# A change to a kernel

A Trainium2 kernel in raw Bass. Each change is traced through the code before it is run; then its result is given, and at the end why.

## The inputs

From the reference program:

~~~python
D_MODEL = 2048
BATCH = 1
SEQ = 1024
DEPTH = 1
DEC_BATCH = 8
DEC_SEQ = 1
PAST_LEN = 1024
PAGE_SIZE = 128
N_META = 16
POOL_WINDOWS = (2, 4, 8, 16)
N_POOL_GROUPS = len(POOL_WINDOWS)
POOL_W = D_MODEL // 2
POOL_GROUP = POOL_W // N_POOL_GROUPS
POOL_PAD = max(POOL_WINDOWS) - 1
ATTN_W = D_MODEL // 2
HEAD_DIM = 128
N_HEADS = ATTN_W // HEAD_DIM
N_KV_HEADS = 2
GQA_GROUP = N_HEADS // N_KV_HEADS
N_IDX_HEADS = 16
IDX_DIM = 64
TOPK_MAX = 256
Q_BLOCK = 128
D_MIX = POOL_W + ATTN_W
SPLIT_WIDTHS = (POOL_W, POOL_W, N_HEADS * HEAD_DIM, N_KV_HEADS * HEAD_DIM, N_KV_HEADS * HEAD_DIM,
                ATTN_W, N_IDX_HEADS * IDX_DIM, IDX_DIM, N_IDX_HEADS)
D_IN_PROJ = sum(SPLIT_WIDTHS)
RMS_EPS = 1e-6
kernel_name = 'hymba_pool_dsa_alibi_step'
_drawn_inputs = setup_inputs
def setup_inputs(seed: int = 0) -> dict:
    key = jax.random.key(seed)
    ks = jax.random.split(key, 14)
    n_pages = PAST_LEN // PAGE_SIZE
    n_used = DEC_BATCH * n_pages
    n_phys = n_used + max(1, n_used // 4)
    nrm = jax.random.normal
    page_table = jax.random.permutation(ks[0], n_phys)[:n_used].reshape(DEC_BATCH, n_pages).astype(jnp.int32)
    return {
        'x_prompt': nrm(ks[1], (BATCH, SEQ, D_MODEL), jnp.float32),
        'x_sample': nrm(ks[2], (DEC_BATCH, DEC_SEQ, D_MODEL), jnp.float32),
        'cache_k': nrm(ks[3], (DEPTH, n_phys, PAGE_SIZE, N_KV_HEADS, HEAD_DIM), jnp.float32),
        'cache_v': nrm(ks[4], (DEPTH, n_phys, PAGE_SIZE, N_KV_HEADS, HEAD_DIM), jnp.float32),
        'cache_idx_k': nrm(ks[5], (DEPTH, n_phys, PAGE_SIZE, IDX_DIM), jnp.float32),
        'state_pool': nrm(ks[6], (DEPTH, DEC_BATCH, POOL_PAD, POOL_W), jnp.float32),
        'page_table': page_table,
        'meta_tokens': nrm(ks[7], (N_META, D_MODEL), jnp.float32),
        'norm_g': 1.0 + 0.1 * nrm(ks[8], (DEPTH, D_MODEL), jnp.float32),
        'w_in': nrm(ks[9], (DEPTH, D_MODEL, D_IN_PROJ), jnp.float32) * D_MODEL ** -0.5,
        'w_pool': nrm(ks[10], (DEPTH, N_POOL_GROUPS, POOL_GROUP, POOL_GROUP), jnp.float32) * POOL_GROUP ** -0.5,
        'pool_scale': 1.0 + 0.1 * nrm(ks[11], (DEPTH, POOL_W), jnp.float32),
        'w_out': nrm(ks[12], (DEPTH, D_MIX, D_MODEL), jnp.float32) * D_MIX ** -0.5,
        'final_norm_g': 1.0 + 0.1 * nrm(ks[13], (D_MODEL,), jnp.float32),
    }
def setup_inputs(seed=0):
    import zlib
    import numpy as np
    out = dict(_drawn_inputs(seed))
    spreads = {}
    factors = {}
    for name, (base, spread) in spreads.items():
        noise = np.random.default_rng([zlib.crc32(name.encode()), seed]).standard_normal(out[name].shape)
        drawn = base * np.exp(spread * noise) if base else spread * noise
        out[name] = jnp.asarray(drawn.astype(out[name].dtype))
    for name, factor in factors.items():
        out[name] = (out[name] * factor).astype(out[name].dtype)
    return out
~~~

## The kernel

This version passes the check below. Parts that the changes do not touch are left out, as marked.

~~~python
from contextlib import ExitStack
import concourse.bass as bass
import numpy as np
from concourse import mybir
F32 = mybir.dt.float32
F32R = mybir.dt.float32r
I32 = mybir.dt.int32
ALU = mybir.AluOpType
ACT = mybir.ActivationFunctionType
AX = mybir.AxisListType
D = 2048
META, SEQ, NSAMP = 16, 1024, 8
L = META + SEQ
T = L + NSAMP
NTILE = -(-T // 128)
TAIL = L - 128 * (NTILE - 1)
POOLW, GROUP, PAD = 1024, 256, 15
HEADS, KVH, HD = 8, 2, 128
# ... lines 19 to 26 left out
KT = D // 128
HALF = KT // 2
NMAIN = C_QI // 128
NQI = IH * ID // 128
NOUT = D // 128
CHUNKS = [(0, 350), (350, 350), (700, T - 700)]
BANK = 512
# ... lines 34 to 45 left out
def keys_of(i):
    return min(128 * (i + 1), L)
# ... lines 48 to 70 left out
def build(nc, io):
# ... lines 72 to 78 left out
    def x_parts(i):
        if i == 0:
            return [(0, META, meta[:, :]), (META, 128 - META, xp[0, 0:128 - META, :])]
        lo = 128 * i - META
        if i < NTILE - 1:
            return [(0, 128, xp[0, lo:lo + 128, :])]
        return [(0, TAIL, xp[0, lo:SEQ, :]), (TAIL, NSAMP, xs_[:, 0, :])]
    X_PARTS = [len(x_parts(i)) for i in range(NTILE)]
    with ExitStack() as top:
        def sem(name):
            return top.enter_context(nc.semaphore(name))
        def sb(name, shape, dt=F32, ctx=top):
            return ctx.enter_context(nc.sbuf_tensor(name, shape, dt))
        ps = top.enter_context(nc.psum_tensor("ps", [128, 8, BANK], F32))
        psf = ps[:, :, :].rearrange("p b c -> p (b c)")
# ... lines 94 to 96 left out
        wraw = sb("wraw", [128, 4, HALF, 128])
        whi = sb("whi", [128, 2, HALF, 128], F32R)
        wlo = sb("wlo", [128, 2, HALF, 128], F32R)
        with ExitStack() as c1:
            opart = sb("opart", [128, HALF, 2, T], F32R, c1)
# ... lines 102 to 112 left out
            with ExitStack() as c2:
                oattn = sb("oattn", [128, HALF, 2, T], F32R, c2)
        with ExitStack() as c1:
            fh = sb("fh", [128, 2, 3, D], F32, c1)
# ... lines 117 to 120 left out
        with ExitStack() as c1:
# ... lines 122 to 125 left out
            khi0 = sb("khi0", [128, 2, HALF, ID + IH], F32R, c1)
            klo0 = sb("klo0", [128, 2, HALF, ID + IH], F32R, c1)
        stage = sb("stage", [128, 2, T])
        score = sb("score", [128, sum(keys_of(i) for i in TOPK_TILES)])
# ... lines 130 to 183 left out
        SOFF = {i: sum(keys_of(j) for j in TOPK_TILES if j < i) for i in TOPK_TILES}
# ... lines 185 to 193 left out
        orow1 = stage
        ring = stage[:, :, :].rearrange("p s t -> p (s t)")[:, 0:4 * BANK].rearrange("p (s c) -> p s c", c=BANK)
        def score_of(i):
            return score[:, SOFF[i]:SOFF[i] + keys_of(i)]
        S = {}
        for name in (
# ... lines 200 to 207 left out
                     "p_turned", "pt_copied", "amax", "aexp", "abias", "normed0", "normed1", "inverse", "dist_made",
# ... lines 209 to 213 left out
                     "lw_hi", "lw_lo", "o_kept", "o_mm", "oa_hi", "oa_lo", "op_hi", "op_lo", "ow_hi", "ow_lo",
# ... lines 215 to 218 left out
        block = top.enter_context(nc.Block())
        B_MAIN = 1 + NQI
        B_OUT = B_MAIN + NMAIN
# ... lines 222 to 231 left out
        def before(n):
            return max(m for m in range(n) if pair(m) == pair(n))
        def loads(n):
            return sum(pair(m) == pair(n) for m in range(n + 1))
        def load_half(q, n, s, src, width=128, add1=0, guard=True):
            p = pair(n)
            if guard:
                q.wait_ge(S["w_lo"], 2 * before(n) + s + 1 + 4 * add1)
            q.dma_start(wraw[:, 2 * p + s, :, 0:width],
                        src[s * HALF * 128:(s + 1) * HALF * 128, :].rearrange("(k p) n -> p k n", p=128)
                        ).then_inc(S[f"w_in{2 * p + s}"], 16)
        def load_block(q, n, src, width=128, i=None, guard=True):
            for s in range(2):
                load_half(q, n, s, src, width, 0 if i is None else i, guard)
        def split_hi(act, n, s, width=128, i=None, first=False):
# ... lines 247 to 252 left out
            nc.scalar.activation(hi[:, s, :, 0:width], wraw[:, 2 * p + s, :, 0:width],
                                 ACT.Copy).then_inc(S["w_hi"], 1)
# ... lines 255 to 261 left out
        def project(pe, n, width=128, i=None, first=False):
            add2, add4 = (0, 0) if i is None else (2 * i, 4 * i)
            if not first:
                pe.wait_ge(S["evac"], before(n) + 1 + add2)
            for s in range(2):
                pe.wait_ge(S["w_lo"], 2 * n + s + 1 + add4)
                for a in range(s * HALF, s * HALF + HALF):
                    last = step(n, a, width)
                last.then_inc(S["w_used"], 1)
        def step(n, a, width=128, chunks=range(len(CHUNKS))):
            s, k = divmod(a, HALF)
            hi, lo = (whi, wlo) if n else (khi0, klo0)
            for w, parts in ((hi, (ahi, alo)), (lo, (ahi,))):
                for m in parts:
                    for c in chunks:
                        t0, tn = CHUNKS[c]
                        last = nc.tensor.matmul(ps[0:width, 3 * pair(n) + c, 0:tn], w[:, s, k, 0:width],
                                                m[:, a, t0:t0 + tn],
# ... lines 280 to 290 left out
        IUNITS = [(i, h, k) for i in TOPK_TILES for h in range(2) for k in range(IH // 2)]
        QUNITS = [(i, h) for i in TOPK_TILES for h in range(2)]
        def steps_of(first, count):
            return [("step", n, a) for n in range(first, first + count) for a in range(KT)]
        def indexer_order():
            steps = steps_of(B_MAIN, NX1)
            order, early = steps[:HALF], steps[HALF:]
            done, cost = 0, [keys_of(i) + 200 for i, _, _ in IUNITS]
            for u in range(len(IUNITS)):
                order.append(("head", u))
                until = len(early) * sum(cost[:u + 1]) // sum(cost)
                order += early[done:until]
                done = until
            return order
        def samples_order():
            steps = steps_of(B_MAIN + NX1, NX - NX1)
            order, done = [], 0
            for count, what in ((8, ("turn", 0)), (2, ("logit", 0)), (3, ("turn", 1)), (2, ("logit", 1)),
                                (3, ("turn", 2)), (2, ("logit", 2)), (3, ("turn", 3)), (2, ("logit", 3)),
                                (4, ("sum", 0))):
                order += steps[done:done + count] + [what]
                done += count
            return order + steps[done:]
        def weights_at(n, a):
            return {HALF - 1: 0, KT - 1: 1}.get(a)
        def step_among(pe, n, a):
            if a == 0:
                pe.wait_ge(S["evac"], before(n) + 1)
            if a % HALF == 0:
                pe.wait_ge(S["w_lo"], 2 * n + a // HALF + 1)
            last = step(n, a)
            if a % HALF == HALF - 1:
# ... lines 323 to 338 left out
        def load_index_keys(q, j, half):
# ... lines 340 to 344 left out
            for b in range(2):
                for k, page in enumerate(page_ids(q, 2 * j + b, first, NPAGES // 2)):
                    q.dma_start(iload[:, j % 2, first + k, b, :], cik[0, bass.ds(page, 1), :, :].rearrange("o s d -> (o s) d")
                                ).then_inc(S[f"ik{half}_in{j % 2}"], 16)
        OUT_CHUNKS = [(0, 384), (384, 384), (768, T - 768)]
        PARTS = NOUT * len(OUT_CHUNKS)
# ... lines 351 to 363 left out
        def load_pages(q, src, b, i):
            for k, page in enumerate(page_ids(q, b)):
                q.dma_start(slot(i)[:, k, :], src[0, bass.ds(page, 1), :, :, :].rearrange("o s d e -> (o s) (d e)")
                            ).then_inc(S[f"page_in{i}"], 16)
        def load_keys(q, b):
            if b == 0:
                q.wait_ge(S["kv_out"], 16 * 6)
            if b == 1:
                q.wait_ge(S["abias"], 4 * KVH * 4)
            if b in (2, 3):
                q.wait_ge(S["pv_mm"], blocks_to(len(AUNITS)))
# ... lines 375 to 383 left out
        def evacuate(act, n, width=128, i=None, func=None, first=False, stored=True, scale=1.0):
# ... lines 385 to 389 left out
            f = func or ACT.Copy
            b = 3 * pair(n)
            nc.scalar.activation(stage[0:width, p, 0:700].rearrange("p (c t) -> p c t", c=2),
                                 ps[0:width, b:b + 2, 0:350], f, scale=scale)
            nc.scalar.activation(stage[0:width, p, 700:T], ps[0:width, b + 2, 0:T - 700],
                                 f, scale=scale).then_inc(S["evac"], 1)
        def store_block(act, n, dst, width=128, i=None):
            p = parity(n)
            add2 = 0 if i is None else 2 * i
            act.wait_ge(S["evac"], n + 1 + add2)
            act.dma_start(dst, stage[0:width, p, :]).then_inc(S[f"stored{p}"], 16)
        ATILES = [8, 7, 6, 5, 4, 3, 2, 1, 0]
        AUNITS = [(i, g) for i in ATILES for g in range(KVH)]
        NHEAD = 4 * len(AUNITS)
        LAG = 6
        def prob_of(u):
            return prob0 if u % 2 == 0 else prob1
        def back_blocks(k):
# ... lines 408 to 427 stand in the diff
                if waiting:
                    order.append(waiting)
# ... lines 430 to 466 stand in the diff
            return max(uses(n) for n in range(B_OUT) if parity(n) == p)
        def out_weights(q, m, first=False):
            if not first:
                q.wait_ge(S["ow_lo"], m - 1)
            q.dma_start(wraw[:, m % 2, :, :],
                        w_out[0, 0:POOLW, 128 * m:128 * m + 128].rearrange("(k p) n -> p k n", p=128)
                        ).then_inc(S[f"w_in{m % 2}"], 16)
        def late_weights(q, j):
            if j < 2:
                q.wait_ge(S["ow_lo"], NOUT - 1 + j)
            elif j < 4:
                q.wait_ge(S["sv_used"], 3)
            else:
                q.wait_ge(S["lw_lo"], j - 3)
            n = j % NOUT
            q.dma_start(wraw[:, j % 4, :, :],
                        w_out[0, POOLW:D, 128 * n:128 * n + 128].rearrange("(k p) n -> p k n", p=128)
                        ).then_inc(S[f"w_in{j % 4}"], 16)
        def out_hi(act, m):
            act.wait_ge(S[f"w_in{m % 2}"], 16 * (loaded_blocks(0) + m // 2 + 1))
            nc.scalar.activation(whi[:, m % 2, :, :], wraw[:, m % 2, :, :], ACT.Copy).then_inc(S["ow_hi"], 1)
# ... lines 488 to 491 left out
        def late_hi(act, j):
            act.wait_ge(S[f"w_in{j % 4}"], 16 * (loaded_blocks(j % 4 // 2) + (NOUT // 2 if j % 4 < 2 else 0) + j // 4 + 1))
            if j < 2:
                act.wait_ge(S["o_mm"], 3 * (NOUT - 1 + j))
            else:
                act.wait_ge(S["l_mm"], j - 1)
            nc.scalar.activation(whi[:, j % 2, :, :], wraw[:, j % 4, :, :], ACT.Copy).then_inc(S["lw_hi"], 1)
        def late_lo(dve, j):
            dve.wait_ge(S["lw_hi"], j + 1)
            nc.vector.tensor_tensor(wlo[:, j % 2, :, :], wraw[:, j % 4, :, :], whi[:, j % 2, :, :].bitcast(F32),
                                    ALU.subtract).then_inc(S["lw_lo"], 1)
        def fill_act(act, n, c, k):
            if k < HALF - 1:
                return
            t0, tn = OUT_CHUNKS[c]
            act.wait_ge(S["o_mm"], 3 * n + c + 1)
            if c == 0 and n < 2:
# ... lines 509 to 515 stand in the diff
                else:
                    late_hi(act, n + 2 - NOUT)
                act.wait_ge(S["o_kept"], 3 * n + 3)
                act.dma_start(part_d[128 * n:128 * n + 128, :], stage[:, n % 2, :]).then_inc(S[f"stored{n % 2}"], 16)
        def fill_dve(dve, n, c, k):
            if k == HALF - 1 and c == len(OUT_CHUNKS) - 1:
                if n + 2 < NOUT:
                    out_lo(dve, n + 2)
                else:
                    late_lo(dve, n + 2 - NOUT)
        def fill_sp(sp, n, c, k):
            if c == 0 and k == 0:
                if n + 2 < NOUT:
                    out_weights(sp, n + 2)
                else:
                    late_weights(sp, n + 2 - NOUT)
        def fill_pe(pe, n, c, k):
            t0, tn = OUT_CHUNKS[c]
            if c == 0 and k == 0:
                pe.wait_ge(S["ow_lo"], n + 1)
            if n == 0 and c == 0:
# ... lines 537 to 545 stand in the diff
        def score_bank(k, w):
            return 0 if k % 2 == 0 else 2048 - (w - 2 * BANK if w > 2 * BANK else 0)
        SAMPLE_BANKS = (0, 1, 2, 5)
        sout = skt[0:HEADS, :, :].rearrange("p a (j c) -> p (a j) c", c=BANK)
        def sample_out(b):
            return ps[0:HEADS, SAMPLE_BANKS[b // 2], 256 * (b % 2):256 * (b % 2) + 256]
        def blocks_to(u):
            return sum(i + 1 for i, _ in AUNITS[:u])
        def tiles_of(c):
            return [t for t in range(3 * c, 3 * c + 3)]
        def x_count(c):
            return sum(X_PARTS[c::3]) + sum(X_PARTS[3 * c:3 * c + 3])
        def dist_of(i):
            if i in SOFF:
                return score_of(i)
            return dist01[:, 128 * (i * (i + 1) // 2):128 * (i * (i + 1) // 2) + keys_of(i)]
        def page_ids(q, b, first=0, count=NPAGES):
            at = b * NPAGES + first
            _, ids = nc.values_load_multi_w_load_instructions(
                pages[0:1, at:at + count], engines=[q.engine], min_val=0, max_val=NPHYS - 1)
            return ids
        @block.sync
        def _(sp):
            sp.dma_start(cst[:, :], consts[:, 0:K_S]).then_inc(S["cst_in"], 16)
            sp.dma_start(pages[:, :], ptab.rearrange("(o b) k -> o (b k)", o=1)).then_inc(S["pages_in"], 16)
            for i in range(NTILE):
                if i >= 3:
                    sp.wait_ge(S["x_turned"], 4 * (i - 2))
                for r0, n, src in x_parts(i):
                    sp.dma_start(xt[r0:r0 + n, i % 3, :], src).then_inc(S[f"x_in{i % 3}"], 16)
# ... lines 576 to 672 left out
            def load_z(u):
                i, g = AUNITS[u]
# ... lines 675 to 691 left out
            def store_kv():
                sp.wait_ge(S["kvtok_kept0"], (NTILE + 1) // 2)
                sp.wait_ge(S["kvtok_kept1"], NTILE // 2)
                keys, values = io["new_k_prompt"][0, 0], io["new_v_prompt"][0, 0]
                sp.dma_start(keys[0:full].rearrange("(t p) g d -> p t (g d)", p=128), ktok[:, :, :]).then_inc(S["kv_out"], 16)
                sp.dma_start(keys[full:L].rearrange("t g d -> t (g d)"), ktail[0:TAIL, :]).then_inc(S["kv_out"], 16)
                sp.dma_start(io["new_k_sample"][0, :, 0].rearrange("b g d -> b (g d)"), ktail[TAIL:TAIL + NSAMP, :]
                             ).then_inc(S["kv_out"], 16)
                sp.dma_start(values[0:full].rearrange("(t p) g d -> p t (g d)", p=128), vtok[:, 0:NTILE - 1, :]
                             ).then_inc(S["kv_out"], 16)
                sp.dma_start(values[full:L].rearrange("t g d -> t (g d)"), vtok[0:TAIL, NTILE - 1, :]
# ... lines 703 to 705 left out
            for what, *x in prompt_order():
                if what == "operand" and x[0] + 2 < HALF:
                    load_operand(x[0] + 2)
                if what == "fill":
                    fill_sp(sp, *x)
                if what != "soft":
# ... lines 712 to 718 left out
                if v is not None:
                    i, g = AUNITS[v]
# ... lines 721 to 725 left out
                    if v + 2 < len(AUNITS):
# ... lines 727 to 729 left out
                if k == 63:
                    sp.wait_ge(S["abias"], 4 * KVH * 7)
# ... lines 732 to 736 left out
            for what, *x in sample_order():
                if what == "fill":
                    fill_sp(sp, *x)
                if what == "keys" and x[0] % (2 * KVH) == KVH and x[0] // KVH + 1 < NSAMP:
# ... lines 741 to 746 left out
            with nc.allow_non_contiguous_dma(reason="32-byte rows"):
                sp.wait_ge(S["sgated"], 1)
                sp.dma_start(mixt[POOLW:D, L:T].rearrange("(h p) t -> p h t", p=128), osamp[:, :, :]
                             ).then_inc(S["os_stored"], 16)
            sp.wait_ge(S["os_stored"], 16)
            for p in range(2):
                sp.wait_ge(S[f"o_stored{p}"], 16 * len(AUNITS[p::2]))
            for k in range(4):
                load_late_operand(k)
            for what, *x in last_order():
                if what == "fill":
                    fill_sp(sp, *x)
                if what == "operand" and x[0] + 4 < HALF:
                    load_late_operand(x[0] + 4)
            def load_part(j):
                c, n = divmod(j, NOUT)
                t0, tn = OUT_CHUNKS[c]
# ... lines 764 to 793 stand in the diff
                for q in range(4):
                    act.wait_ge(S["x_turned"], 4 * i + q + 1)
                    c = cols_of(i)
                    nc.scalar.activation(ahi[:, 4 * q:4 * q + 4, 128 * i:128 * i + c],
                                         ps[:, TBANKS[q], :].rearrange("p (k t) -> p k t", k=4)[:, :, 0:c],
                                         ACT.Copy).then_inc(S["a_hi"], 1)
            for i in range(NTILE):
                n = cols_of(i)
                act.wait_ge(S[f"x_in{i % 3}"], 16 * sum(X_PARTS[i % 3:i + 1:3]))
                if i:
                    act.wait_ge(S["x_sqrt"], i)
                nc.scalar.activation(xsq[0:n, :], xt[0:n, i % 3, :], ACT.Square,
                                     accum_out=nst[0:n, 0, i:i + 1]).then_inc(S["x_sq"], 1)
                act.wait_ge(S["x_rms"], i + 1)
                nc.scalar.activation(nst[0:n, 3, i:i + 1], nst[0:n, 2, i:i + 1], ACT.Sqrt).then_inc(S["x_sqrt"], 1)
                if i:
                    turned_hi(i - 1)
# ... lines 811 to 829 left out
            nc.scalar.activation(khi[:, :], relub[:, :], ACT.Copy).then_inc(S["ki_hi"], 1)
            def query_hi(n):
# ... lines 832 to 836 left out
                nc.scalar.activation(qst[:, n % 2, :, 0:c], qraw[:, :, 0:c], ACT.Copy).then_inc(S["q_hi"], 1)
            query_hi(0)
            act.wait_ge(S["ki_lo"], 1)
            for what, *x in indexer_order():
# ... lines 841 to 848 left out
                rows, w = rows_of(i), keys_of(i)
# ... lines 850 to 854 left out
            for what, *x in samples_order():
                if what == "step":
                    step_act(act, *x)
                if what == "turn":
# ... lines 859 to 862 left out
                    nc.scalar.activation(ikt[:, 0:PAST], psf[:, 3072:3072 + PAST], ACT.Copy).then_inc(S["ik_copied"], 1)
# ... lines 864 to 877 left out
            nc.scalar.activation(ulrow[:, :], psf[0:PAD + NSAMP, 3072:4096], ACT.Copy).then_inc(S["ul_kept"], 1)
            act.wait_ge(S["st_summed"], 1)
            nc.scalar.activation(sst[:, :, :], psf[:, 3072:3072 + 64].rearrange("p (c b) -> p c b", b=NSAMP),
                                 ACT.Copy).then_inc(S["st_kept"], 1)
# ... lines 882 to 884 left out
            def pool_group(g, i2, func, first=False, heads=None):
                for q in range(4):
# ... lines 887 to 892 left out
                    if q == 0:
# ... lines 894 to 897 left out
                        nc.scalar.activation(psg[:, :], psc[:, bass.ds(g * 2, 2)], ACT.Copy).then_inc(S["psg_kept"], 1)
# ... lines 899 to 905 left out
                for x in range(6):
                    m, c = divmod(x, 3)
                    t0, tn = CHUNKS[c]
                    act.wait_ge(S["p_mm"], g * 6 + x + 1)
                    nc.scalar.activation(pt[:, m, t0:t0 + tn], ps[:, 6 + x % 2, 0:tn], ACT.Identity,
                                         scale=psg[:, m:m + 1]).then_inc(S["p_scaled"], 1)
            groups = POOLW // GROUP
            pool_group(0, 0, ACT.Copy, first=True, heads=0)
            with act.Fori(1, 2) as g:
                pool_group(g, g * 2, ACT.Copy, heads=4)
            with act.Fori(2, groups - 1) as g:
                pool_group(g, g * 2, ACT.Copy)
            for q in range(4):
# ... lines 919 to 921 left out
                r0 = (n - B_MAIN) * 128
                store_block(act, n, proj[r0:r0 + 128, :])
# ... lines 924 to 934 left out
            for x in range(6):
                m, c = divmod(x, 3)
                t0, tn = CHUNKS[c]
                act.wait_ge(S["p_mm"], g * 6 + x + 1)
                nc.scalar.activation(pt[:, m, t0:t0 + tn], ps[:, 6 + x % 2, 0:tn], ACT.Identity,
                                     scale=psc[:, g * 2 + m:g * 2 + m + 1]).then_inc(S["p_scaled"], 1)
            for n in range(B_GRP + 4 * groups, B_OUT):
# ... lines 942 to 944 left out
                r0 = (n - B_MAIN) * 128
                store_block(act, n, proj[r0:r0 + 128, :])
# ... lines 947 to 950 left out
            nc.scalar.activation(akh[:, :, :], kin[:, :, 0:L], ACT.Copy).then_inc(S["ak_hi"], 1)
            def query_parts(s):
# ... lines 953 to 956 left out
                nc.scalar.activation(qh[:, s % 2, :, 0:c], qin[:, :, 0:c], ACT.Copy).then_inc(S["aq_hi"], 1)
            query_parts(0)
            nc.scalar.activation(knew[:, :, :], kin[:, :, L:T], ACT.Copy).then_inc(S["knew_kept"], 1)
            for i in range(0, NTILE, 2):
                n = cols_of(i)
                act.wait_ge(S["kv_turned"], i + 1)
                nc.scalar.activation(key_rows(i)[0:n, :], ps[0:n, i % 6, 0:KVH * HD], ACT.Copy)
                nc.scalar.activation(vtok[0:n, i, :], ps[0:n, i % 6, KVH * HD:2 * KVH * HD],
                                     ACT.Copy).then_inc(S["kvtok_kept0"], 1)
            out_hi(act, 0)
            out_hi(act, 1)
            def operand_hi(k):
                act.wait_ge(S[f"operand_in{k % 2}"], 16 * (k // 2 + 1))
                nc.scalar.activation(opart[:, k, 0, :], orow1[:, k % 2, :], ACT.Copy).then_inc(S["op_hi"], 1)
            for what, *x in prompt_order():
                if what == "operand":
                    operand_hi(*x)
                if what == "fill":
                    fill_act(act, *x)
                if what == "turn":
                    v, j, t = x
                    i = AUNITS[v][0]
# ... lines 979 to 983 left out
                    nc.scalar.activation(pts[0:kn, t % 2, 0:w], ps[0:kn, 6 + t % 2, 0:w], ACT.Copy
                                         ).then_inc(S["pt_copied"], 1)
                if what != "soft":
                    continue
                k = x[0]
                if k < NHEAD and k % (4 * KVH) == 4 * KVH - 3 and k // (4 * KVH) + 1 < NTILE:
                    query_parts(k // (4 * KVH) + 1)
                if 1 <= k <= NHEAD:
                    u, r = divmod(k - 1, 4)
                    n, w = rows_of(AUNITS[u][0]), keys_of(AUNITS[u][0])
                    act.wait_ge(S["amax"], k)
                    p = prob_of(u)[0:n, r, 0:w]
                    h = 4 * AUNITS[u][1] + r
                    nc.scalar.activation(p, p, ACT.Exp, bias=ast[0:n, 0, u % NPROB, r:r + 1], scale=slope(h),
                                         accum_out=ast[0:n, 1, u % NPROB, r:r + 1]).then_inc(S["aexp"], 1)
                if k % 2 and 3 <= k < NHEAD + 2:
                    u, r = divmod(k - 2, 4)
                    n, w = rows_of(AUNITS[u][0]), keys_of(AUNITS[u][0])
                    act.wait_ge(S["inverse"], (k - 1) // 2)
                    p = prob_of(u)[0:n, r, 0:w]
                    nc.scalar.activation(p, p, ACT.Copy, scale=ast[0:n, 2, u % NPROB, r:r + 1]).then_inc(S["normed1"], 1)
            for what, *x in sample_order():
                if what == "fill":
                    fill_act(act, *x)
                if what == "keys" and x[0] < NSAMP * KVH:
                    m = x[0]
                    act.wait_ge(S["sk_turned"], m + 1)
                    if m == 0:
                        act.wait_ge(S["p_turned"], blocks_to(len(AUNITS)))
                    if m >= 2:
                        act.wait_ge(S["sqk"], m - 1)
                    nc.scalar.activation(skt[:, m % 2, :], psf[:, 2048 + 1024 * (m % 2):3072 + 1024 * (m % 2)],
                                         ACT.Copy).then_inc(S["sk_copied"], 1)
                if what == "keys" and x[0] == NSAMP * KVH:
# ... lines 1018 to 1021 left out
                if what == "probs":
                    act.wait_ge(S["sp_turned"], 1)
                    for p in range(2):
                        act.wait_ge(S[f"o_stored{p}"], 16 * len(AUNITS[p::2]))
                    nc.scalar.activation(spt[:, 0:NPAGES, :], ps[:, 7, :].rearrange("p (j r) -> p j r", r=64), ACT.Copy)
                    nc.scalar.activation(spt[0:1, NPAGES, :], ps[0:1, 4, 0:64], ACT.Copy).then_inc(S["spt_copied"], 1)
                if what == "values" and x[0] % 2:
                    j = x[0] // 2
                    act.wait_ge(S["sv_used"], 2 * j + 2)
                    nc.scalar.activation(sout[:, j, :], ps[0:HEADS, SAMPLE_BANKS[j], :], ACT.Copy).then_inc(S["so_copied"], 1)
            def late_operand_hi(k):
                act.wait_ge(S["sv_used"], NSAMP)
                act.wait_ge(S[f"operand_in{k % 4}"], 16 * ((HALF // 2 if k % 4 < 2 else 0) + k // 4 + 1))
                nc.scalar.activation(oattn[:, k, 0, :], orow2[:, k % 4, :], ACT.Copy).then_inc(S["oa_hi"], 1)
            for what, *x in last_order():
                if what == "fill":
                    fill_act(act, *x)
                if what == "operand":
                    late_operand_hi(*x)
            def squares(t, c0, c1, row):
                c, n = t // 3, cols_of(t)
                done = t + (3 if c == 2 and c0 else 0)
                if done:
                    act.wait_ge(S["squared"], done)
                act.wait_ge(S["h_added"], NOUT * c + c1 // 128)
                nc.scalar.activation(sqj[0:n, c0:c1], fh[0:n, c % 2, t % 3, c0:c1], ACT.Square,
# ... lines 1048 to 1051 left out
            def store_y(i):
                act.wait_ge(S["f_done"], i + 1)
                for r0, n, _ in x_parts(i):
                    if i == 0 and r0 == 0:
                        continue
                    if i == NTILE - 1 and r0:
                        dst = io["y_sample"][:, 0, :]
                    else:
                        lo = 128 * i - META + r0
                        dst = io["y_prompt"][0, lo:lo + n, :]
                    act.dma_start(dst, fh[r0:r0 + n, i // 3 % 2, i % 3, :]).then_inc(S[f"y_out{min(i // 3, 1)}"], 16)
            EARLY_COLS = 12 * 128
            for j in range(PARTS):
                c, n = divmod(j, NOUT)
# ... lines 1066 to 1075 left out
            for t in tiles_of(2):
                squares(t, EARLY_COLS, D, 0)
            roots(2)
            for t in tiles_of(2):
# ... lines 1080 to 1083 left out
        @block.vector
        def _(dve):
# ... lines 1086 to 1091 left out
            def turned_lo(i):
                for q in range(4):
# ... lines 1094 to 1096 left out
                    nc.vector.tensor_tensor(alo[:, 4 * q:4 * q + 4, out],
                                            ps[:, TBANKS[q], :].rearrange("p (k t) -> p k t", k=4)[:, :, 0:c],
# ... lines 1099 to 1150 left out
            for what, *x in indexer_order():
# ... lines 1152 to 1164 left out
                nc.vector.scalar_tensor_tensor(out=out, in0=relu_of(u)[0:rows, 0:keys_of(i)],
# ... lines 1166 to 1175 left out
            def largest(count, tiles=TOPK_TILES):
                for m, t in enumerate(TOPK_TILES):
# ... lines 1178 to 1182 left out
                dve.wait_ge(S["maxed"], count)
            def take(count, tiles=TOPK_TILES):
                for m, t in enumerate(TOPK_TILES):
# ... lines 1186 to 1190 left out
                dve.wait_ge(S["taken"], count)
            early = 0
            for what, *x in samples_order():
                if what == "sum":
# ... lines 1195 to 1197 left out
                if what == "turn" and x[0] % 2 == 0:
# ... lines 1199 to 1213 left out
            for what, *x in samples_order():
                after = after or what == "sum"
# ... lines 1216 to 1221 left out
            blocks = B_OUT - first
            assert early + blocks == ROUNDS and blocks % 2 == 0
            with dve.Fori(0, blocks // 2) as i:
# ... lines 1225 to 1230 left out
            for t in TOPK_TILES:
# ... lines 1232 to 1234 left out
                chain(nc.vector.scalar_tensor_tensor(out=x, in0=x, scalar=cst[0:n, K_TQ + t:K_TQ + t + 1],
                                                     in1=spos[0:n, 0:keys_of(t)], op0=ALU.add, op1=ALU.add))
            for t in range(FIRST_TOPK):
                nc.vector.tensor_scalar(dist_of(t), spos[:, 0:keys_of(t)], cst[:, K_TQ + t:K_TQ + t + 1], None,
# ... lines 1239 to 1250 left out
            for i in range(1, NTILE, 2):
                n = cols_of(i)
                dve.wait_ge(S["kv_turned"], i + 1)
                nc.vector.tensor_copy(key_rows(i)[0:n, :], ps[0:n, i % 6, 0:KVH * HD])
                nc.vector.tensor_copy(vtok[0:n, i, :], ps[0:n, i % 6, KVH * HD:2 * KVH * HD]).then_inc(S["kvtok_kept1"], 1)
# ... lines 1256 to 1258 left out
            def operand_lo(k):
                dve.wait_ge(S["op_hi"], k + 1)
                nc.vector.tensor_tensor(opart[:, k, 1, :], orow1[:, k % 2, :], opart[:, k, 0, :].bitcast(F32),
                                        ALU.subtract).then_inc(S["op_lo"], 1)
            def normalize(u, r):
                i, g = AUNITS[u]
                n, w = rows_of(i), keys_of(i)
# ... lines 1266 to 1273 left out
            def gate(u):
                i, g = AUNITS[u]
# ... lines 1276 to 1282 left out
                nc.vector.tensor_tensor(osb[:, u % 2, :, 0:n],
                                        ps[:, 2, 0:4 * n].rearrange("p (h t) -> p h t", h=4),
                                        zin[:, u % 2, :, 0:n], ALU.mult).then_inc(S["gated"], 1)
            for what, *y in prompt_order():
                if what == "operand":
                    operand_lo(*y)
                if what == "fill":
                    fill_dve(dve, *y)
                if what != "soft":
                    continue
                k = y[0]
                if k < NHEAD:
                    u, r = divmod(k, 4)
                    i, g = AUNITS[u]
                    n, w = rows_of(i), keys_of(i)
# ... lines 1298 to 1303 left out
                    nc.vector.tensor_tensor_reduce(x, dist_of(i)[0:n, :], psf[0:n, o:o + w], 1.0, NEG_TAKEN, ALU.add,
                                                   ALU.max, peak).then_inc(S["abias"], 1)
                    dve.wait_ge(S["abias"], k + 1)
                    nc.vector.tensor_scalar(peak, peak, -slope(4 * g + r), None, ALU.mult).then_inc(S["amax"], 1)
                if 2 <= k < NHEAD + 2:
                    normalize(*divmod(k - 2, 4))
                if k < NHEAD and k % 8 == 6 and k // 8 + 1 < NTILE:
# ... lines 1311 to 1354 left out
            def join(j):
                t0, tn = OUT_CHUNKS[j // NOUT]
# ... lines 1357 to 1362 left out
            def add_residual(j):
# ... lines 1364 to 1366 left out
                if n == 0:
                    dve.wait_ge(S[f"x_in{c}"], 16 * x_count(c))
# ... lines 1369 to 1396 left out
            for p in range(2):
                dve.wait_ge(S[f"stored{p}"], 16 * (stored_blocks(p) + NOUT // 2))
# ... lines 1399 to 1414 left out
        def _(pe):
# ... lines 1416 to 1540 left out
            with pe.Fori(0, POOLW // GROUP) as g:
# ... lines 1542 to 1545 left out
                for x in range(6):
                    m, c = divmod(x, 3)
                    t0, tn = CHUNKS[c]
# ... lines 1549 to 1561 left out
            for i in range(NTILE):
# ... lines 1563 to 1569 left out
                for b in range(2 * KVH):
                    at = slice(128 * i, 128 * i + n)
                    src = kin[:, b, at] if b < KVH else vin[:, b - KVH, at] if i < NTILE - 1 else vtail[:, b - KVH, :]
# ... lines 1573 to 1578 left out
            def scores(k):
# ... lines 1580 to 1584 left out
                if k >= 2:
                    pe.wait_ge(S["abias"], k - 1)
# ... lines 1587 to 1594 left out
            def turn(v, j, t):
# ... lines 1596 to 1606 left out
            def weigh(v, j, t):
# ... lines 1608 to 1613 left out
                if j == 0 and v == 0:
                    pe.wait_ge(S["abias"], 7)
# ... lines 1616 to 1626 left out
            pe.wait_ge(S["abias"], NHEAD)
            pe.wait_ge(S["pt_copied"], blocks_to(len(AUNITS)))
            def sample_scores(m):
                if m < NSAMP * KVH:
# ... lines 1631 to 1633 left out
                    if m == 1:
                        pe.wait_ge(S["gated"], len(AUNITS))
# ... lines 1636 to 1658 left out
            def turn_probs():
# ... lines 1660 to 1662 left out
                nc.tensor.transpose(ps[0:1, 4, 0:64], sprob[:, PAST:PAST + 1], ident[0:64, 0:64]).then_inc(S["sp_turned"], 1)
# ... lines 1664 to 1706 left out
            for j in range(PARTS):
                t0, tn = OUT_CHUNKS[j // NOUT]
# ... lines 1709 to 1722 left out
        def _(pool):
# ... lines 1724 to 1728 left out
            for i in range(NTILE):
                n = cols_of(i)
                pool.wait_ge(S[f"x_in{i % 3}"], 16 * sum(X_PARTS[i % 3:i + 1:3]))
# ... lines 1732 to 1756 left out
            for g in range(POOLW // GROUP):
# ... lines 1758 to 1760 left out
                for c in range(2):
                    u = pu[:, c, :]
                    a, b = pt[:, 0, :], pt[:, 1, :]
                    src, dst, step = u, a, 1
                    while step < w:
                        nc.gpsimd.tensor_copy(dst[:, 0:step], src[:, 0:step])
                        chain(nc.gpsimd.tensor_tensor(dst[:, step:L], src[:, step:L], src[:, 0:L - step], ALU.add))
                        src, dst, step = dst, (b if dst is a else a), 2 * step
# ... lines 1769 to 1798 left out
def kernel(**inputs):
# ... lines 1800 to 1804 left out
    io = {n: nc.dram_tensor(n, a.shape, mybir.dt.from_np(a.dtype), kind="ExternalInput").ap()
          for n, a in arrays.items()}
    for n, shape in _OUTS:
        io[n] = nc.dram_tensor(n, shape, F32, kind="ExternalOutput").ap()
# ... lines 1809 to 1811 left out
~~~

## The check

Each version is built for the chip and then run in the instruction-level simulator with its race detector on. The run must end, and the outputs must be finite and agree with the reference within bounds. A version can fail by a data race, a semaphore race, a deadlock, NaN or inf, wrong values, a read of memory that it has not written, or a refusal by the build. The simulator fills memory that was never written with NaN and refuses most reads of bytes that still belong to an earlier tile. The race detector takes semaphore waits and drains, with what follows from them, as order. Queue order serves between TensorE's matmuls and transposes, except in the row-tile case below; on another engine it does not order a compute instruction's write after an earlier compute instruction's read, whatever the distance. It also counts as data races, when nothing orders them, two engines on one PSUM bank and 32-partition quadrant, reads included; two matmuls from different row tiles of one tiling mode into one bank and quadrant; and two Pool instructions in which different Q7 cores both read or both write the same 16 partitions, the cores being counted from each operand's start partition. A wait on an engine's compute instruction covers its earlier compute instructions. Most reads of SBUF or PSUM bytes last written under another tensor's name are refused, padding included.

## Change 1, to the kernel above

~~~diff
--- before.py
+++ after.py
@@ -408,20 +408,19 @@
             if k < LAG:
                 return []
             v, r = divmod(k - LAG, 4)
-            if v >= len(AUNITS) or r == 3:
+            if v >= len(AUNITS) or r >= 2:
                 return []
             i = AUNITS[v][0]
-            return [(v, j) for j in range(r * (i + 1) // 3, (r + 1) * (i + 1) // 3)]
+            return [(v, j) for j in range(r * (i + 1) // 2, (r + 1) * (i + 1) // 2)]
         def gated_at(k):
             v, r = divmod(k - LAG - 4, 4)
             return v if r == 0 and 0 <= v < len(AUNITS) else None
         LAST_K = NHEAD + LAG + 1
-        FILLS = [("fill", n, c, k) for n in range(NOUT) for c in range(len(OUT_CHUNKS)) for k in range(HALF)]
-        IN_PROMPT, IN_SAMPLES = 216, 96
+        FILLS = [[("fill", n, c, k) for k in range(HALF)] for n in range(NOUT) for c in range(len(OUT_CHUNKS))]
+        IN_PROMPT, IN_SAMPLES = 27, 12
         def prompt_order():
-            fills = FILLS[:IN_PROMPT]
-            first = 8
-            cost = [0 if k < first else 350 + (keys_of(AUNITS[k // 4][0]) if k < NHEAD else 100) for k in range(LAST_K)]
+            free = [k for k in range(HALF + 1, LAST_K) if not back_blocks(k)]
+            cost = [350 + (keys_of(AUNITS[k // 4][0]) if k < NHEAD else 100) for k in free]
             order, waiting, done, t = [], None, 0, 0
             for k in range(LAST_K):
                 order.append(("score", k))
@@ -430,37 +429,43 @@
                     waiting = None
                 if k < HALF:
                     order.append(("operand", k))
-                until = len(fills) * sum(cost[:k + 1]) // sum(cost)
                 blocks = back_blocks(k)
-                here, share = fills[done:until], max(1, len(blocks))
-                done = until
-                for x in range(share):
-                    if x < len(blocks):
-                        order.append(("turn", *blocks[x], t))
+                if not blocks:
+                    order.append(("soft", k))
+                for x, block in enumerate(blocks):
+                    order.append(("turn", *block, t))
                     if x == 0:
                         order.append(("soft", k))
-                    order += here[x * len(here) // share:(x + 1) * len(here) // share]
-                    if x < len(blocks):
-                        if waiting:
-                            order.append(waiting)
-                        waiting = ("weigh", *blocks[x], t)
-                        t += 1
-            assert not waiting
+                    if waiting:
+                        order.append(waiting)
+                    waiting = ("weigh", *block, t)
+                    t += 1
+                if k in free:
+                    until = IN_PROMPT * sum(cost[:free.index(k) + 1]) // sum(cost)
+                    for chunk in FILLS[done:until]:
+                        order += chunk
+                    done = until
+            assert not waiting and done == IN_PROMPT
             return order
         def sample_order():
-            fills = FILLS[IN_PROMPT:IN_PROMPT + IN_SAMPLES]
-            order, done = [], 0
-            for count, what in ([(3, ("keys", m)) for m in range(NSAMP * KVH + 1)] + [(17, ("probs", 0)), (4, ("copied", 0))]
-                                + [(3, ("values", b)) for b in range(NSAMP)]):
-                order += fills[done:done + count] + [what]
-                done += count
-            return order + fills[done:]
+            before = ([("keys", m) for m in (1, 4, 7, 10, 13, 16)] + [("probs", 0)] * 3 + [("copied", 0)]
+                      + [("values", b) for b in (3, 6)])
+            order, done = [], IN_PROMPT
+            for what in ([("keys", m) for m in range(NSAMP * KVH + 1)] + [("probs", 0), ("copied", 0)]
+                         + [("values", b) for b in range(NSAMP)]):
+                for _ in range(before.count(what)):
+                    order += FILLS[done]
+                    done += 1
+                order.append(what)
+            assert done == IN_PROMPT + IN_SAMPLES
+            return order
         def last_order():
-            fills = FILLS[IN_PROMPT + IN_SAMPLES:]
             order = []
-            for k in range(HALF):
-                order += [("operand", k)] + fills[k * len(fills) // HALF:(k + 1) * len(fills) // HALF]
+            for k, chunk in enumerate(FILLS[IN_PROMPT + IN_SAMPLES:]):
+                order += ([("operand", k)] if k < HALF else []) + chunk
             return order
+        def fill_bank(q):
+            return 7 if q >= IN_PROMPT + IN_SAMPLES and q % 2 else 3
         def loaded_blocks(p):
             return sum(pair(n) == p for n in range(B_OUT))
         def stored_blocks(p):
@@ -509,7 +514,8 @@
                 act.wait_ge(S["op_lo"], HALF)
             if c == 0 and n >= 2:
                 act.wait_ge(S[f"stored{n % 2}"], 16 * (stored_blocks(n % 2) + n // 2))
-            nc.scalar.activation(stage[:, n % 2, t0:t0 + tn], ps[:, 3, 0:tn], ACT.Copy).then_inc(S["o_kept"], 1)
+            nc.scalar.activation(stage[:, n % 2, t0:t0 + tn], ps[:, fill_bank(3 * n + c), 0:tn],
+                                 ACT.Copy).then_inc(S["o_kept"], 1)
             if c == len(OUT_CHUNKS) - 1:
                 if n + 2 < NOUT:
                     out_hi(act, n + 2)
@@ -537,9 +543,10 @@
                 pe.wait_ge(S["op_lo"], k + 1)
                 pe.wait_ge(S["abias"], 8)
             elif k == 0:
-                pe.wait_ge(S["o_kept"], 3 * n + c)
+                q = 3 * n + c
+                pe.wait_ge(S["o_kept"], q - (q > IN_PROMPT + IN_SAMPLES))
             for w, x in ((whi, 0), (whi, 1), (wlo, 0)):
-                last = nc.tensor.matmul(ps[:, 3, 0:tn], w[:, n % 2, k, :], opart[:, k, x, t0:t0 + tn],
+                last = nc.tensor.matmul(ps[:, fill_bank(3 * n + c), 0:tn], w[:, n % 2, k, :], opart[:, k, x, t0:t0 + tn],
                                         start=k == 0 and w is whi and x == 0, stop=k == HALF - 1 and w is wlo)
             if k == HALF - 1:
                 last.then_inc(S["o_mm"], 1)
@@ -764,30 +771,32 @@
                 if j >= 4:
                     sp.wait_ge(S["l_kept"], j - 3)
                 sp.dma_start(part[:, j % 4, 0:tn], part_d[128 * n:128 * n + 128, t0:t0 + tn]).then_inc(S[f"part_in{j % 4}"], 16)
-            def load_x(c):
-                for t in tiles_of(c):
-                    for r0, n, src in x_parts(t):
-                        sp.dma_start(fh[r0:r0 + n, c % 2, t - 3 * c, :], src).then_inc(S[f"x_in{c}"], 16)
+            def load_x(c, t):
+                for r0, n, src in x_parts(3 * c + t):
+                    sp.dma_start(fh[r0:r0 + n, c % 2, t, :], src).then_inc(S[f"x_in{c}"], 16)
             late_weights(sp, 2)
             late_weights(sp, 3)
             sp.wait_ge(S["o_mm"], PARTS)
             for p in range(2):
                 sp.wait_ge(S[f"stored{p}"], 16 * (stored_blocks(p) + NOUT // 2))
             load_part(0)
+            for t in range(3):
+                load_x(0, t)
             load_part(1)
-            load_x(0)
             load_part(2)
             load_part(3)
             for j in range(PARTS):
                 if j + 4 < PARTS:
                     late_weights(sp, j + 4)
                     load_part(j + 4)
-                if j == 1:
-                    load_x(1)
+                if j in (5, 7, 9):
+                    load_x(1, (j - 5) // 2)
+                if j == 11:
                     sp.dma_start(fg[:, :], fin_g.partition_broadcast(128)).then_inc(S["fg_in"], 16)
                 if j == NOUT + 10:
                     sp.wait_ge(S["y_out0"], 16 * 3)
-                    load_x(2)
+                if NOUT + 10 <= j < NOUT + 13:
+                    load_x(2, j - NOUT - 10)
         @block.scalar
         def _(act):
             def turned_hi(i):
~~~

### Trace

1. Hunks in order.
   - `back_blocks`: a unit's blocks fall on r = 0, 1 instead of r = 0, 1, 2. It touches turn/weigh order, banks 6/7 and bank 2.
   - `FILLS` becomes 48 chunks of 8 steps, with `IN_PROMPT, IN_SAMPLES = 27, 12`.
   - `prompt_order`, `sample_order` and `last_order` place whole chunks.
   - `fill_bank(q)`: bank 7 for odd q >= 39, otherwise bank 3.
   - `fill_act` and `fill_pe` use that bank, and the `o_kept` wait is loosened.
   - The final SP section: `load_x` goes tile by tile. It touches `fh`, `fg`, `x_in0..2`, `fg_in` and `y_out0`.

2. Chunk counts. NOUT = 16 with 3 column chunks gives 48. The old 216 and 96 steps are 27 and 12 chunks of 8, so the section boundaries do not move. The `before` list in `sample_order` holds 6 + 3 + 1 + 2 = 12 entries, and each names an item that exists: keys 0..16, values 0..7. The local list hides the function `before` only inside that routine, which does not call it. `last_order` gets 48 − 39 = 9 chunks with operands 0..7 ahead of the first eight. Counts close.

3. Are all blocks still emitted? For i = 8, r = 0 gives j 0..3 and r = 1 gives 4..8. For i = 3 they are 0..1 and 2..3. For i = 0, r = 0 gives `range(0, 0)` and r = 1 gives j = 0. Every j occurs once, in order, so `blocks_to` still holds.

4. Is a probability turned too early? Unit v starts at k = 6 + 4v at the earliest, as before. Head r = 3 is normalized at soft k = 4v + 5 (`normalize(*divmod(k - 2, 4))`, and the ACT branch with odd k). That soft precedes `score` 4v + 6, and so the first turn. Blocks formerly on r = 2 now come on r <= 1, still after all four heads. Closed.

5. Soft and weigh order. With no blocks, `("soft", k)` is appended once; with blocks it follows the first turn, so once per k. A pending weigh is emitted after the next turn, or after the next score by `if waiting: order.append(waiting)`. The last block is v = 17, r = 1, k = 75, and score 76 flushes its weigh. LAST_K = 72 + 6 + 1 = 79, so the `not waiting` half of the assertion holds.
   Unit v's last weigh is emitted by k = 4v + 8, ahead of its gate at soft k = 4v + 10. The next unit's first turn is at that same k at the earliest, but its weigh comes after that soft, so bank 2 is read by `gate` before it in the list. Turn t + 1 still comes after weigh t − 1, which frees the `pts` slot. No cycle arises.

6. Fill positions. `free` starts at k = 9: back_blocks(9) has r = 3 and is empty. Then come 12, 13, 16, 17 and on to k = 70, 74 (i = 0, r = 0) and 78 (v = 18). At k = 78 the cumulative cost equals the total, so `until` = 27 and the assertion passes. Operands 0..7 are listed at k = 0..7, ahead of every fill, so `op_lo` can be met.

7. Can a bank-3 fill meet a score? For odd k, `score_bank` with w = 1040 starts at column 2048 − 16 = 2032, inside bank 3. Only tile 8 has w = 1040, and ATILES puts it at k = 0..7. Tile 7 has w = 1024 and starts at 2048, bank 4. The first fill keeps `pe.wait_ge(S["abias"], 8)`, after the DVE reads of k = 0..7. Closed by that line.

8. Can whole chunks deadlock? PE chunk q at k = 0 waits for `o_kept` from an earlier chunk, and ACT's chunk waits for `o_mm` of the same chunk. At n = 2, c = 0, SP's `out_weights(4)` waits for `ow_lo` 3, which `fill_dve` of n = 0 supplies. `out_hi(4)` comes at the end of n = 2, after that load. Every printed fill wait points to an item at or before its own place in the shared list. Samples and the last section use the same list on SP, ACT, DVE and PE. Nothing turns round.

9. New `o_kept` wait. q = 39 is in bank 7 and waits for 39. q = 40 is in bank 3 and waits for 39, which covers q = 38, that bank's previous reader. q = 41 waits for 40, covering q = 39 in bank 7. q = 47 waits for 46, covering q = 45. ACT may read bank 7 while PE fills bank 3: different banks, which the Trainium skill allows. Each chunk is contiguous, so its `start` clears only its own bank's bits and no other open fill group is there. `tn` is at most 384, within 512 columns.

10. Earlier users of bank 7. Prompt probability turns are copied before `pe.wait_ge(S["pt_copied"], blocks_to(len(AUNITS)))`. Sample key turns in banks 6–7 are copied by ACT as `sk_copied`. The probability read `ps[:, 7, :]` belongs to the `spt` copies ending in `spt_copied`; PE needs `spt` for the value products, which precede `last_order`. The wait line is left out. `SAMPLE_BANKS` are 0, 1, 2 and 5.
    Which bank holds the turned sample output read for `sgated` is left out, so no conflict can be shown there. It remains the main uncertainty.

11. Later users of bank 7. The late product's banks are left out. q = 47 is read by ACT before `late_hi(1)` in its queue. `late_lo(1)` waits for `lw_hi` 2, so a late product waiting on the second `lw_lo` is also past that read, since a wait on an engine's compute instruction covers its earlier compute ones. Only late j = 0 could precede it, and its weights come from `late_hi(0)`, after q = 44. A j = 0 product in bank 7 would be needed for a clash, and no printed line shows one.

12. `fill_act` stage writes. `stage[:, n % 2, t0:t0 + tn]` is unchanged, with `op_lo` HALF for n < 2 and `stored` beyond. The store still waits for `o_kept` 3n + 3.

13. `load_x(0, t)` moves ahead of `load_part(1)` but stays after `sp.wait_ge(S["o_mm"], PARTS)`, so PE has finished with `opart`, whose space `fh` takes. The `fh` size is unchanged. Each tile writes the same slice `fh[r0:r0 + n, c % 2, t, :]`.

14. Delayed loads. Tiles of c = 1 are issued at j = 5, 7, 9; DVE needs `x_in1` at part 16. At j = 9 SP waits for `l_kept` 10 and `lw_lo` 10, both well before 16. `fg` is issued at j = 11; its use needs finished row norms, and the first group's columns end at part 15. To get there SP waits only for `l_kept` 12, so no cycle forms.
    For c = 2, `y_out0` is waited for at j = 26, then tiles go out at 26, 27, 28. The count 16 * 3 is right: tile 0 skips its meta part and tiles 1 and 2 store once each. At j = 28 SP needs `l_kept` 29, ahead of DVE's `x_in2` wait at part 32. The increments still total `x_count(c)`, and the wait is for the full total, so partial completions cannot meet it.

15. Weighing. The orders are consistent, the counts match, and the looser `o_kept` wait matches the alternating banks. The riskiest new access is the odd fill in bank 7. Among fills it is closed by `pe.wait_ge(S["o_kept"], q - (q > IN_PROMPT + IN_SAMPLES))`; against sample probabilities it depends on `spt_copied`. What remains is a bank race with the turned sample output or the first late product, in lines left out. The forecast is a pass.

Verdict before the run: it passes the check (chance of passing: 82 in 100).

### Result

The version passed the check. It also gave the right result on a Trainium2 chip.

## Why change 1 passed

A near version failed with a data race:

~~~text
PsumBankConflict: PSUM bank conflict (core 0): DVE READ(ps) and the earlier PE WRITE(ps) both use PSUM bank 3, partitions 0-31, and nothing orders them: the earlier instruction is PE instruction #7217 and engine DVE is only synchronized with PE instructions through #7214.
Prior Instruction I-10249 :  PE Matmult out=[dt.float32@ps_set+1536:[[4096, 128], [1, 384]]] in=[dt.float32r@opart_set:[[16768, 128], [1, 384]], dt.float32r@wlo_set:[[2048, 128], [1, 128]]] start_tensor_calc=False stop_tensor_calc=False tile_size=(128, 128) tile_position=(0, 0) 
[cut]
~~~

From that version to this one:

~~~diff
--- before.py
+++ after.py
@@ -422,5 +422,5 @@
             free = [k for k in range(HALF + 1, LAST_K) if not back_blocks(k)]
             cost = [350 + (keys_of(AUNITS[k // 4][0]) if k < NHEAD else 100) for k in free]
-            order, waiting, done, t = [], None, 1, 0
+            order, waiting, done, t = [], None, 0, 0
             for k in range(LAST_K):
                 order.append(("score", k))
@@ -441,8 +441,6 @@
                     waiting = ("weigh", *block, t)
                     t += 1
-                if 1 <= k <= HALF:
-                    order.append(FILLS[0][k - 1])
                 if k in free:
-                    until = 1 + (IN_PROMPT - 1) * sum(cost[:free.index(k) + 1]) // sum(cost)
+                    until = IN_PROMPT * sum(cost[:free.index(k) + 1]) // sum(cost)
                     for chunk in FILLS[done:until]:
                         order += chunk
@@ -544,4 +542,5 @@
             if n == 0 and c == 0:
                 pe.wait_ge(S["op_lo"], k + 1)
+                pe.wait_ge(S["abias"], 8)
             elif k == 0:
                 q = 3 * n + c
~~~

The place most open to a break is the first output fill in bank 3. For the first tile in `ATILES`, `w` is 1040, so `score_bank` for odd `k` starts at 2048 − 16 = 2032. The DVE read `psf[0:n, o:o + w]` then takes the last 16 columns of bank 3.

Only scores 0 to 7 have that width. Here the fills begin at k = 9, in list order after score 9, which itself waits `pe.wait_ge(S["abias"], k - 1)`, that is 8. The first chunk also keeps `pe.wait_ge(S["abias"], 8)`. Either puts all eight DVE reads first.

The near version appended `FILLS[0][k - 1]` from k = 1 to `HALF` and lacked that wait. Its message names a PE write at `ps_set+1536`, which is 3 × 512, bank 3. It has 384 columns and the unshifted `opart` and `wlo` addresses, which fits step 0 of chunk 0. The DVE read is likely score 1's. DVE was ordered only through PE instruction #7214, before #7217.

The rule comes from the message and the check, and the Trainium skill's PSUM page agrees: two engines on one bank and quadrant must be ordered, even at disjoint columns. The original kernel printed the `abias` 8 wait too, and it protected the fill there.

The trace in hindsight. Step 7 decided it: it found the score tail at column 2032 in bank 3, limited it to k = 0..7 and closed it with the `abias` 8 wait. One clause is false: step 14 says that SP waits only for `l_kept` 12 before the `fg` load, but `late_weights(sp, j + 4)` at j = 11 also waits for `lw_lo` 12; the run ended, so no cycle forms. Recounted: 27 + 12 + 9 = 48 chunks, the last block at k = 75, `o_kept` 39 for q = 40 covering q = 38, and three stores on `y_out0`.

Steps 10 and 11 rested on left-out lines for the other users of bank 7, and step 14 on left-out lines for the first use of `fg`. The pass settles those doubts for the simulator, and the right result on the chip agrees.

To carry over. When filler matmuls are moved among other PSUM work, compute the bank of every read's first and last column, for the widest tile too, and find the wait that orders each such read before the filler's first write.
